# Packed dt projection with a fold matmul, and the SSD state decay moved to the Pool engine

A Trainium2 kernel in raw Bass, reviewed for correctness before it was run.

## The reference

~~~python
import jax, jax.numpy as jnp
from jax import lax
import numpy as np
D_MODEL = 2048
BATCH = 1
SEQ = 1024
DEPTH = 1
D_MIX = D_MODEL
D_CONV = D_MIX // 2
CONV_GROUPS = 8
CONV_WIDTH = 31
D_SSD = D_MIX - D_CONV
SSD_HEAD_DIM = 64
SSD_HEADS = D_SSD // SSD_HEAD_DIM
SSD_GROUPS = 2
SSD_STATE = 128
SSD_CONV_WIDTH = 4
SSD_CHUNK = 128
SSD_XBC = D_SSD + 2 * SSD_GROUPS * SSD_STATE
D_IN_TOTAL = 2 * D_CONV + D_SSD + SSD_XBC + SSD_HEADS
N_EXPERTS = 32
N_EXPERT_GROUPS = 8
EXPERTS_PER_GROUP = N_EXPERTS // N_EXPERT_GROUPS
TOP_K = 2
D_EXPERT = 512
MOE_BLOCK = 128
EPS = 1e-6
kernel_name = "hymba_conformer_ssd_grouped_moe_adaln"
def rms_norm(x, w):
    xf = x.astype(jnp.float32)
    y = xf * lax.rsqrt(jnp.mean(xf * xf, axis=-1, keepdims=True) + EPS)
    return (y * w.astype(jnp.float32)).astype(x.dtype)
def modulate(h, shift, scale):
    return h * (1 + scale[:, None, :]) + shift[:, None, :]
def causal_depthwise_conv(x, w, b):
    k, ch = w.shape
    y = lax.conv_general_dilated(
        x, w[:, None, :].astype(x.dtype), window_strides=(1,),
        padding=((k - 1, 0),), dimension_numbers=("NWC", "WIO", "NWC"),
        feature_group_count=ch)
    return y + b.astype(x.dtype)
def conformer_conv_group(a, g, dw_w, dw_b, ln_w, ln_b):
    u = a * jax.nn.sigmoid(g)
    u = causal_depthwise_conv(u, dw_w, dw_b)
    bsz, seq, ch = u.shape
    uf = u.astype(jnp.float32).reshape(bsz, seq, CONV_GROUPS, ch // CONV_GROUPS)
    mu = jnp.mean(uf, axis=-1, keepdims=True)
    var = jnp.mean(jnp.square(uf - mu), axis=-1, keepdims=True)
    uf = ((uf - mu) * lax.rsqrt(var + EPS)).reshape(bsz, seq, ch)
    uf = uf * ln_w.astype(jnp.float32) + ln_b.astype(jnp.float32)
    return jax.nn.silu(uf).astype(a.dtype)
def segsum(a):
    cs = jnp.cumsum(a, axis=-1)
    diff = cs[..., :, None] - cs[..., None, :]
    t = a.shape[-1]
    mask = jnp.tril(jnp.ones((t, t), dtype=bool))
    return jnp.where(mask, diff, -jnp.inf)
def ssd_chunked_scan(x, dt, a, bm, cm):
    bsz, seq, nh, hp = x.shape
    ng, ns = bm.shape[-2:]
    r = nh // ng
    q = SSD_CHUNK
    nc = seq // q
    xd = (x.astype(jnp.float32) * dt[..., None]).reshape(bsz, nc, q, ng, r, hp)
    da = (dt * a).reshape(bsz, nc, q, ng, r).transpose(0, 3, 4, 1, 2)
    bm = bm.astype(jnp.float32).reshape(bsz, nc, q, ng, ns)
    cm = cm.astype(jnp.float32).reshape(bsz, nc, q, ng, ns)
    da_cs = jnp.cumsum(da, axis=-1)
    decay_in = jnp.exp(segsum(da))
    cb = jnp.einsum("bclgn,bcsgn->bcgls", cm, bm)
    y_diag = jnp.einsum("bcgls,bgrcls,bcsgrp->bclgrp", cb, decay_in, xd)
    decay_states = jnp.exp(da_cs[..., -1:] - da_cs)
    states = jnp.einsum("bclgn,bgrcl,bclgrp->bcgrpn", bm, decay_states, xd)
    chunk_decay = jnp.exp(da_cs[..., -1])
    def step(h, inp):
        s_c, d_c = inp
        return h * d_c[..., None, None] + s_c, h
    h0 = jnp.zeros((bsz, ng, r, hp, ns), jnp.float32)
    _, prev = lax.scan(step, h0, (states.transpose(1, 0, 2, 3, 4, 5),
                                  chunk_decay.transpose(3, 0, 1, 2)))
    prev = prev.transpose(1, 0, 2, 3, 4, 5)
    y_off = jnp.einsum("bclgn,bcgrpn,bgrcl->bclgrp", cm, prev, jnp.exp(da_cs))
    return (y_diag + y_off).reshape(bsz, seq, nh, hp)
def ssd_group(z, xbc, dt_raw, conv_w, conv_b, a_log, dt_bias, d_skip, norm_w):
    bsz, seq, _ = z.shape
    gn = SSD_GROUPS * SSD_STATE
    xbc = jax.nn.silu(causal_depthwise_conv(xbc, conv_w, conv_b))
    xs = xbc[..., :D_SSD].reshape(bsz, seq, SSD_HEADS, SSD_HEAD_DIM)
    bm = xbc[..., D_SSD:D_SSD + gn].reshape(bsz, seq, SSD_GROUPS, SSD_STATE)
    cm = xbc[..., D_SSD + gn:].reshape(bsz, seq, SSD_GROUPS, SSD_STATE)
    dt = jax.nn.softplus(dt_raw.astype(jnp.float32) + dt_bias.astype(jnp.float32))
    a = -jnp.exp(a_log.astype(jnp.float32))
    y = ssd_chunked_scan(xs, dt, a, bm, cm)
    y = y + d_skip.astype(jnp.float32)[:, None] * xs.astype(jnp.float32)
    y = y.reshape(bsz, seq, D_SSD) * jax.nn.silu(z.astype(jnp.float32))
    yg = y.reshape(bsz, seq, SSD_GROUPS, D_SSD // SSD_GROUPS)
    yg = yg * lax.rsqrt(jnp.mean(yg * yg, axis=-1, keepdims=True) + EPS)
    return (yg.reshape(bsz, seq, D_SSD) * norm_w.astype(jnp.float32)).astype(z.dtype)
def grouped_route(h2d, w_router, router_bias):
    t = h2d.shape[0]
    s = jax.nn.sigmoid((h2d @ w_router).astype(jnp.float32))
    s_sel = s + router_bias.astype(jnp.float32)
    grp = s_sel.reshape(t, N_EXPERT_GROUPS, EXPERTS_PER_GROUP)
    grp_score = jnp.sum(lax.top_k(grp, TOP_K)[0], axis=-1)
    best = jnp.argmax(grp_score, axis=-1)
    keep = jnp.arange(N_EXPERT_GROUPS)[None, :] == best[:, None]
    masked = jnp.where(keep[..., None], grp, -jnp.inf).reshape(t, N_EXPERTS)
    _, idx = lax.top_k(masked, TOP_K)
    gw = jnp.take_along_axis(s, idx, axis=-1)
    gw = gw / jnp.sum(gw, axis=-1, keepdims=True)
    return idx, gw
def routed_experts(h2d, idx, gw, w_gate, w_up, w_down):
    t, d = h2d.shape
    n_assign = t * TOP_K
    e_flat = idx.reshape(n_assign)
    tok_flat = jnp.arange(n_assign) // TOP_K
    g_flat = gw.reshape(n_assign)
    order = jnp.argsort(e_flat)
    e_sorted, tok_sorted, g_sorted = e_flat[order], tok_flat[order], g_flat[order]
    counts = jnp.bincount(e_flat, length=N_EXPERTS)
    starts = jnp.cumsum(counts) - counts
    padded = ((counts + MOE_BLOCK - 1) // MOE_BLOCK) * MOE_BLOCK
    pends = jnp.cumsum(padded)
    pstarts = pends - padded
    dest = pstarts[e_sorted] + (jnp.arange(n_assign) - starts[e_sorted])
    n_blocks = n_assign // MOE_BLOCK + N_EXPERTS
    buf = jnp.zeros((n_blocks * MOE_BLOCK, d), h2d.dtype).at[dest].set(h2d[tok_sorted])
    block_expert = jnp.minimum(
        jnp.searchsorted(pends, jnp.arange(n_blocks) * MOE_BLOCK, side="right"),
        N_EXPERTS - 1)
    def expert_block(args):
        xb, e = args
        hb = jax.nn.silu(xb @ w_gate[e]) * (xb @ w_up[e])
        return hb @ w_down[e]
    out = lax.map(expert_block, (buf.reshape(n_blocks, MOE_BLOCK, d), block_expert))
    out = out.reshape(n_blocks * MOE_BLOCK, d)
    contrib = out[dest] * g_sorted[:, None].astype(out.dtype)
    return jnp.zeros((t, d), h2d.dtype).at[tok_sorted].add(contrib)
def hybrid_layer(x, c_act, w_mod, b_mod, norm1_w, w_in, conv_dw_w, conv_dw_b,
                 conv_ln_w, conv_ln_b, ssd_conv_w, ssd_conv_b, a_log, dt_bias,
                 d_skip, ssd_norm_w, w_out, norm2_w, w_router, router_bias,
                 w_gate, w_up, w_down):
    bsz, seq, d = x.shape
    mod = c_act @ w_mod + b_mod
    sh1, sc1, g1, sh2, sc2, g2 = jnp.split(mod, 6, axis=-1)
    h = modulate(rms_norm(x, norm1_w), sh1, sc1)
    proj = h @ w_in
    cuts = [D_CONV, 2 * D_CONV, 2 * D_CONV + D_SSD, 2 * D_CONV + D_SSD + SSD_XBC]
    conv_a, conv_g, z, xbc, dt_raw = jnp.split(proj, cuts, axis=-1)
    y_conv = conformer_conv_group(conv_a, conv_g, conv_dw_w, conv_dw_b, conv_ln_w, conv_ln_b)
    y_ssd = ssd_group(z, xbc, dt_raw, ssd_conv_w, ssd_conv_b, a_log, dt_bias, d_skip, ssd_norm_w)
    mix = jnp.concatenate([y_conv, y_ssd], axis=-1) @ w_out
    x = x + g1[:, None, :] * mix
    h = modulate(rms_norm(x, norm2_w), sh2, sc2).reshape(bsz * seq, d)
    idx, gw = grouped_route(h, w_router, router_bias)
    y = routed_experts(h, idx, gw, w_gate, w_up, w_down).reshape(bsz, seq, d)
    return x + g2[:, None, :] * y
def setup_inputs(seed: int = 0) -> dict:
    key = jax.random.key(seed)
    ks = jax.random.split(key, 26)
    f32 = jnp.float32
    n = lambda k, s, sc: jax.random.normal(k, s, f32) * sc
    gn = SSD_GROUPS * SSD_STATE
    dt0 = jnp.exp(jax.random.uniform(ks[13], (DEPTH, SSD_HEADS), f32)
                  * (np.log(0.1) - np.log(1e-3)) + np.log(1e-3))
    return {
        "x": n(ks[0], (BATCH, SEQ, D_MODEL), 1.0),
        "c": n(ks[1], (BATCH, D_MODEL), 1.0),
        "w_mod": n(ks[2], (DEPTH, D_MODEL, 6 * D_MODEL), 0.5 * D_MODEL ** -0.5),
        "b_mod": n(ks[3], (DEPTH, 6 * D_MODEL), 0.02),
        "norm1_w": 1.0 + n(ks[4], (DEPTH, D_MODEL), 0.02),
        "w_in": n(ks[5], (DEPTH, D_MODEL, D_IN_TOTAL), D_MODEL ** -0.5),
        "conv_dw_w": n(ks[6], (DEPTH, CONV_WIDTH, D_CONV), CONV_WIDTH ** -0.5),
        "conv_dw_b": n(ks[7], (DEPTH, D_CONV), 0.02),
        "conv_ln_w": 1.0 + n(ks[8], (DEPTH, D_CONV), 0.02),
        "conv_ln_b": n(ks[9], (DEPTH, D_CONV), 0.02),
        "ssd_conv_w": n(ks[10], (DEPTH, SSD_CONV_WIDTH, SSD_XBC), SSD_CONV_WIDTH ** -0.5),
        "ssd_conv_b": n(ks[11], (DEPTH, SSD_XBC), 0.02),
        "a_log": jnp.log(jax.random.uniform(ks[12], (DEPTH, SSD_HEADS), f32, 1.0, 16.0)),
        "dt_bias": dt0 + jnp.log(-jnp.expm1(-dt0)),
        "d_skip": 1.0 + n(ks[14], (DEPTH, SSD_HEADS), 0.02),
        "ssd_norm_w": 1.0 + n(ks[15], (DEPTH, D_SSD), 0.02),
        "w_out": n(ks[16], (DEPTH, D_MIX, D_MODEL), D_MIX ** -0.5),
        "norm2_w": 1.0 + n(ks[17], (DEPTH, D_MODEL), 0.02),
        "w_router": n(ks[18], (D_MODEL, N_EXPERTS), D_MODEL ** -0.5),
        "router_bias": n(ks[19], (N_EXPERTS,), 0.01),
        "w_gate": n(ks[20], (DEPTH, N_EXPERTS, D_MODEL, D_EXPERT), D_MODEL ** -0.5),
        "w_up": n(ks[21], (DEPTH, N_EXPERTS, D_MODEL, D_EXPERT), D_MODEL ** -0.5),
        "w_down": n(ks[22], (DEPTH, N_EXPERTS, D_EXPERT, D_MODEL), D_EXPERT ** -0.5),
        "final_norm_w": 1.0 + n(ks[23], (D_MODEL,), 0.02),
    }
def reference(x, c, w_mod, b_mod, norm1_w, w_in, conv_dw_w, conv_dw_b, conv_ln_w,
              conv_ln_b, ssd_conv_w, ssd_conv_b, a_log, dt_bias, d_skip, ssd_norm_w,
              w_out, norm2_w, w_router, router_bias, w_gate, w_up, w_down,
              final_norm_w):
    c_act = jax.nn.silu(c)
    for i in range(DEPTH):
        x = hybrid_layer(x, c_act, w_mod[i], b_mod[i], norm1_w[i], w_in[i],
                         conv_dw_w[i], conv_dw_b[i], conv_ln_w[i], conv_ln_b[i],
                         ssd_conv_w[i], ssd_conv_b[i], a_log[i], dt_bias[i],
                         d_skip[i], ssd_norm_w[i], w_out[i], norm2_w[i],
                         w_router, router_bias, w_gate[i], w_up[i], w_down[i])
    return rms_norm(x, final_norm_w)
_drawn_inputs = setup_inputs
def setup_inputs(seed=0):
    import zlib
    import numpy as np
    out = dict(_drawn_inputs(seed))
    spreads = {}
    factors = {'norm1_w': 3.723,
     'conv_dw_b': 13.842,
     'conv_ln_w': 21.635,
     'conv_ln_b': 23.286,
     'ssd_conv_b': 10.229,
     'd_skip': 51.264,
     'ssd_norm_w': 18.681,
     'final_norm_w': 8.13,
     'norm2_w': 4.422}
    for name, (base, spread) in spreads.items():
        noise = np.random.default_rng([zlib.crc32(name.encode()), seed]).standard_normal(out[name].shape)
        drawn = base * np.exp(spread * noise) if base else spread * noise
        out[name] = __import__('jax').numpy.asarray(drawn.astype(out[name].dtype))
    for name, factor in factors.items():
        out[name] = (out[name] * factor).astype(out[name].dtype)
    return out
~~~

## The kernel before

This version passed the check below.

Parts that the change does not touch are left out, as marked.

~~~python
from contextlib import ExitStack
import numpy as np
import concourse.bass as bass
from concourse import mybir
F32 = mybir.dt.float32
U32 = mybir.dt.uint32
I32 = mybir.dt.int32
F32R = mybir.dt.float32r
ALU = mybir.AluOpType
ACT = mybir.ActivationFunctionType
X = mybir.AxisListType.X
ds = bass.ds
P = 128
D = 2048
KT = D // P
SEQ = 1024
TT = SEQ // P
DC = 1024
DS = 1024
CT = DC // P
TAPS = 31
STAPS = 4
XBC = DS + 4 * P
XT = XBC // P
H = 16
HD = 64
COL_G, COL_Z, COL_XBC, COL_DT = DC, 2 * DC, 2 * DC + DS, 2 * DC + DS + XBC
E = 32
G = 8
FE = 512
FT = FE // P
BLK = 64
EG = E // G
PACK, SHIFT = 4, 6
MAX_ITEMS = 2 * SEQ // BLK + E - 1
NI = MAX_ITEMS + 3
NONE = 8192
EPS = 1e-6
BIG = 1e30
V_TAP, V_CB, V_LNW, V_LNB, V_STAP, V_SB, V_SNW, V_D, NV = 0, 31, 32, 33, 34, 38, 39, 40, 41
# ... lines 41 to 47 left out
def hybrid_layer(nc, x, c, w_mod, b_mod, norm1_w, w_in, conv_dw_w, conv_dw_b, conv_ln_w, conv_ln_b,
# ... lines 49 to 53 left out
    def scratch(name, shape, dt=F32):
        return nc.dram_tensor(name, shape, dt, kind="Internal").ap()
# ... lines 56 to 67 left out
    def sem(name):
        assert name not in sems
        sems[name] = nc.alloc_semaphore(name=name)
# ... lines 71 to 75 left out
    def sb(stack, name, shape, dt=F32):
        return stack.enter_context(nc.sbuf_tensor(name, shape, dt))
# ... lines 78 to 81 left out
    with top:
        ps = top.enter_context(nc.psum_tensor("ps", [P, 8 * 512], F32))
# ... lines 84 to 104 left out
        NA, NB = CT, XT // 3
        EARLY, LATE, CHUNKS = 5, 6, 7
        MOD_COLS = (2 * D, 4 * D, 3 * D, 5 * D)
        with ExitStack() as st:
# ... lines 109 to 137 left out
            rstd = sb(st, "rstd", [P, TT])
            dsk = sb(st, "dsk", [P, H])
            xin = nc.alloc_sbuf_tensor_at("xin", [P, TT, D], F32, offset=hh_at)
            wmA = nc.alloc_sbuf_tensor_at("wmA", [P, 4, 1024], F32, offset=slot_at)
            wmB = nc.alloc_sbuf_tensor_at("wmB", [P, 4, 1024], F32, offset=hh_at + 12 * SEQ * 4)
            wmC = nc.alloc_sbuf_tensor_at("wmC", [P, 1, 1024], F32, offset=u_at)
            wmD = nc.alloc_sbuf_tensor_at("wmD", [P, 3, 1024], F32, offset=wil_at)
            mrows = nc.alloc_sbuf_tensor_at("mrows", [P, 512], F32, offset=u_at + 4096)
            junk = nc.alloc_sbuf_tensor_at("junk", [P, D], mybir.dt.bfloat16, offset=sq_at)
            vrow = nc.alloc_sbuf_tensor_at("vrow", [V_D, XBC], F32, offset=acc_at)
            mrow = nc.alloc_sbuf_tensor_at("mrow", [3 * KT, P], F32, offset=acc_at + XBC * 4)
            htmp = (acc, dd, sq)
            vcur = sb(st, "vcur", [P, NV])
            vcur3 = sb(st, "vcur3", [P, 3, NV])
            meanr = nc.alloc_sbuf_tensor_at("meanr", [P, P], F32R, offset=mean_at)
            wdh = nc.alloc_sbuf_tensor_at("wdh", [P, KT, H], F32R, offset=sq_at)
            wdl = nc.alloc_sbuf_tensor_at("wdl", [P, KT, H], F32R, offset=sq_at + KT * H * 4)
            wdt = dd[:, 5 * TT * H:5 * TT * H + KT * H].rearrange("p (t h) -> p t h", h=H)
            dtb = sb(st, "dtb", [P, H])
            acol = sb(st, "acol", [P, H])
            s_const = sem("const_ready")
            s_cl, s_ml3, s_vrow, s_vz = sem("c_loaded"), sem("mod_rows_loaded"), sem("vrow_loaded"), sem("vrow_zeroed")
            s_cact = sem("c_activated")
            s_x = [sem(f"x_loaded{j}") for j in range(TT)]
            s_wm = [sem(f"wmod_loaded{q}") for q in range(12)]
            s_mv, s_mrow, s_zb, s_pick = sem("wmod_summed"), sem("mod_rows_copied"), sem("sum_banks_zeroed"), sem("pick_ready")
            s_mr, s_ahi, s_alo, s_shi, s_slo = (sem("mean_rounded"), sem("conv_rounded"), sem("conv_low_ready"),
                                                sem("squares_rounded"), sem("squares_low_ready"))
            s_std, s_sqd, s_xn, s_xtr, s_rst = (sem("x_std"), sem("x_squared"), sem("x_normed"),
                                                sem("x_transposed"), sem("x_rstd"))
            s_xea, s_xed = sem("x_evacuated_by_scalar"), sem("x_evacuated_by_vector")
            s_mcol, s_vtr, s_colv, s_mods = sem("mod_columns"), sem("vecs_transposed"), sem("mod_rows_read"), sem("mods_ready")
            dx = [dd[:, TT * H * n:TT * H * (n + 1)].rearrange("p (j h) -> p j h", h=H) for n in range(8)]
            s_da, s_cs0, s_csr, s_cse, s_cst, s_dcs = (sem("da_ready"), sem("cs_summed"), sem("cs_copied"), sem("cs_exp_ready"),
                                                       sem("cs_stored"), sem("dt_decayed"))
            s_w = [sem(f"w_in_loaded{s}") for s in range(3)]
            s_wr, s_wsp = sem("w_in_rounded"), [sem(f"w_in_split{s}") for s in range(3)]
            s_wu = [sem(f"w_in_used{s}") for s in range(3)]
            s_mt, s_mh, s_hl, s_wdr, s_wds = (sem("h_modulated"), sem("h_rounded"), sem("h_split"),
                                              sem("w_dt_rounded"), sem("w_dt_split"))
            mslot = [wm2[:, 0, :], wm2[:, 1, :], u[:, TAPS - 1:]]
# ... lines 179 to 202 left out
            NPART = 4
            PT = KT // NPART
            PW = PT * P
            WM_SLOTS = [0, 1, 2, 3, 4, 5, 6, 7, 0, 1, 2, 3, 4, 0, 1, 2] + [(3, 4, 8, 9, 10, 11, 0, 1, 2)[n % 9] for n in range(3 * KT)]
# ... lines 207 to 218 left out
            EVAC_BY_VECTOR = (0, 1, 5, 7)
# ... lines 220 to 242 left out
            s_wo = [nc.alloc_semaphore(name=f"w_out_loaded{q}") for q in range(3)]
# ... lines 244 to 264 left out
            BANK_Y, BANK_O, BANK_X, BANK_C, BANK_T = 0, 1024, 2048, 3072, 3584
# ... lines 266 to 277 left out
            def heads(a):
                return a.rearrange("p (h d) -> p h d", d=HD)
            def per_head(a, j):
                return a[:, j, :, None].broadcast_to((P, H, HD))
            def toks(part, g, j):
# ... lines 283 to 287 left out
            def ssd_sync(sp):
                def load(j):
# ... lines 290 to 295 left out
                    if j >= 3:
                        sp.wait_ge(s_yo, j - 2)
                    if j > 0:
                        sp.dma_start(xc[:, j % 3, :, :], xbc_d[:, :, cols].rearrange("a p n -> p a n")).then_inc(s_ch[j % 3], 16)
# ... lines 300 to 304 left out
                LAST = xbc_tile(XT - 1)
# ... lines 306 to 328 left out
            def pe_x(pe, j):
                pe.wait_ge(s_hst, j + 1)
                if j == 0:
                    pe.wait_ge(s_x5, 16)
# ... lines 333 to 357 left out
            def pe_off(pe, j):
                pe.wait_ge(s_hst, j + 1)
                pe.wait_ge(s_a, j)
                for g in range(2):
                    last = pe.matmul(ps[:, BANK_O + 512 * g:BANK_O + 512 * g + 512], xc[:, j % 3, 10 + g, :],
                                     hst[:, 8 * g:8 * g + 8, :].rearrange("p h d -> p (h d)"), start=True, stop=True)
                last.then_inc(s_yo, 1)
            def pe_states(pe, j):
                pe.wait_ge(s_xdd, j + 1)
# ... lines 367 to 405 left out
            def ssd_scalar(act):
                def copy_z(j):
                    act.wait_ge(s_zt, j + 1)
                    if j >= 2:
                        act.wait_ge(s_yz, j - 1)
                    act.activation(zt[:, j % 2, :], ps[:, BANK_X:BANK_X + DS], ACT.Copy).then_inc(s_zc, 1)
                def copy_b(j):
                    act.wait_ge(s_cbp, j + 1)
                    if j >= 2:
                        act.wait_ge(s_st, j - 1)
                    act.activation(btok[:, j % 2, :, :].rearrange("p g n -> p (g n)"),
                                   ps[:, BANK_C + 2 * P:BANK_C + 4 * P], ACT.Copy).then_inc(s_bt, 1)
                def decay(j, g):
                    if g == 0:
                        act.wait_ge(s_csb[j % 3], 16 * (j // 3) + 16)
                        if j >= 3:
                            act.wait_ge(s_yo, j - 2)
                    for h in range(8 * g, 8 * g + 8):
                        ins = act.activation(ee[:, j % 3, h, :], csb[:, j % 3, h, :], ACT.Relu, scale=-1.0,
# ... lines 425 to 437 left out
                def round_y(j, g):
                    act.wait_ge(s_ytr, 2 * j + g + 1)
                    act.activation(toks(0, g, j), tiles(ps[:, BANK_T:BANK_T + 512]), ACT.Copy).then_inc(s_hi, 1)
                act.wait_ge(s_wu[2], 2 * (NA + NB))
                for g in range(2):
# ... lines 443 to 466 left out
            def ssd_vector(dve):
# ... lines 468 to 478 left out
                def x_dt(j):
                    dve.wait_ge(s_xt, j + 1)
                    dve.wait_ge(s_xdd, j)
                    dve.tensor_tensor(xd[:], heads(ps[:, BANK_X:BANK_X + DS]), per_head(dtt, j), ALU.mult).then_inc(s_xd, 1)
                def lower(j, g):
                    dve.wait_ge(s_hi, 2 * j + g + 1)
                    dve.tensor_tensor(toks(1, g, j), tiles(ps[:, BANK_T:BANK_T + 512]), toks(0, g, j).bitcast(F32),
                                      ALU.subtract).then_inc(s_lo, 1)
                dve.wait_ge(s_wu[2], 2 * (NA + NB))
                dve.memset(hst[:], 0.0).then_inc(s_hst, 1)
                for q in range(CT):
                    dve.tensor_scalar(diagd[:, q, :], ident[:], vecs[:, q, V_D:V_D + 1], None, ALU.mult).then_inc(s_dg, 1)
                mask(0)
                x_dt(0)
                mask(1)
                for j in range(TT):
                    y = yt[:, j % 2, :]
                    dve.wait_ge(s_yo, j + 1)
                    dve.tensor_tensor(heads(y), heads(ps[:, BANK_O:BANK_O + DS]), per_head(ecs, j), ALU.mult).then_inc(s_a, 1)
                    if j + 1 < TT:
                        dve.wait_ge(s_hst, j + 1)
                        dve.tensor_tensor(hst[:], hst[:], per_head(elast, j), ALU.mult).then_inc(s_b, 1)
                    dve.wait_ge(s_a, j + 1)
                    dve.tensor_tensor(y, y, ps[:, BANK_Y:BANK_Y + DS], ALU.add).then_inc(s_ysm, 1)
                    if j + 1 < TT:
                        dve.wait_ge(s_st, j + 1)
                        dve.wait_ge(s_b, j + 1)
                        dve.tensor_tensor(hst[:], hst[:], heads(ps[:, BANK_X:BANK_X + DS]), ALU.add).then_inc(s_hst, 1)
                    if j > 0:
                        lower(j - 1, 0)
                    if j + 1 < TT:
                        x_dt(j + 1)
                    dve.wait_ge(s_ysm, j + 1)
                    dve.wait_ge(s_zc, j + 1)
                    dve.tensor_tensor(y, y, zt[:, j % 2, :], ALU.mult).then_inc(s_yz, 1)
                    if j + 2 < TT:
                        mask(j + 2)
# ... lines 516 to 530 left out
            with nc.Block() as block:
# ... lines 532 to 574 left out
                def _(pool):
                    pool.memset(vrow[:], 0.0).then_inc(s_vz, 1)
                    pool.memset(ident[:], 0.0).then_inc(s_const, 1)
                    pool.memset(ones[:], 1.0).then_inc(s_const, 1)
                    pool.memset(tri[:], 1.0).then_inc(s_const, 1)
# ... lines 580 to 596 left out
                    for r in range(CHUNKS * KT):
                        m, turn = mod_slot(r)
                        if r % KT == 1 and r > KT:
                            store_mod(r // KT - 1)
                        if r == EARLY * NA + 2:
                            pool.wait_ge(s_conv, NA)
                        if turn > 0:
                            pool.wait_ge(s_wm2u[m], turn)
                        pool.dma_start(mslot[m], wm2_v[:, r % KT, mod_col(r):mod_col(r) + 1024]).then_inc(s_wm2[m], 16)
                    store_mod(CHUNKS - 1)
                    pool.wait_ge(s_wu[2], 2 * (NA + NB))
                    for j in range(TT):
                        pool.wait_ge(s_xd, j + 1)
                        if j > 0:
                            pool.wait_ge(s_st, j)
                        pool.tensor_tensor(xdd[:], xd[:], per_head(decs, j), ALU.mult).then_inc(s_xdd, 1)
                def tile_done(eng, r, it):
                    if isinstance(it, int) and it == 0:
                        eng.wait_ge(s_wu[r], 2)
                        return
                    k = 2 * r + 1
                    eng.wait_ge(s_wu[k % 3], 2 * it + k // 3 + 1)
                def round_w(act, k, it):
                    s = k % 3
                    act.wait_ge(s_w[s], 32 * it + 16 * (k // 3) + 16)
                    act.wait_ge(s_wu[s], 2 * it + k // 3)
                    act.activation(wih[:, s, :, :], wraw_i[:, s, :, :], ACT.Copy).then_inc(s_wr, 1)
                def split_w(dve, k, it):
                    s = k % 3
                    dve.wait_ge(s_wr, 6 * it + k + 1)
                    dve.tensor_tensor(wil[:, s, :, :], wraw_i[:, s, :, :], wih[:, s, :, :].bitcast(F32),
                                      ALU.subtract).then_inc(s_wsp[s], 1)
                def proj(pe, r, it, halves=(0, 1)):
                    for q in halves:
# ... lines 631 to 678 left out
                def _(pe):
# ... lines 680 to 700 left out
                    for j in range(TT):
# ... lines 702 to 715 left out
                        if j == TT - 2:
# ... lines 717 to 722 left out
                            pe.transpose(ps[:, xt_bank(4 * TT):xt_bank(4 * TT) + 3 * KT], mrow[:],
                                         ident[0:3 * KT, 0:3 * KT]).then_inc(s_vtr, 1)
                    pe.wait_ge(s_pick, 1)
                    mod_columns(0)
# ... lines 727 to 741 left out
                        proj(pe, 1, it)
                        pe_mean(pe, it, split)
                        pe.wait_ge(s_z, it)
                        proj(pe, 2, it, halves=(0,))
                        pe_var(pe, it, split)
                        proj(pe, 2, it, halves=(1,))
                    pe.wait_ge(s_mr, 1)
                    with pe.Fori(1, NA) as it:
                        three(it, True)
                    three(NA, False)
                    def dt_proj():
                        pe.wait_ge(s_wds, 1)
                        pe.wait_ge(s_sd, NA)
                        for h in range(2):
                            for t in range(KT):
                                for n, (w, x_) in enumerate(((wdh, hh), (wdl, hh), (wdh, hl))):
                                    last = pe.matmul(ps[0:H, 3072 + 512 * h:3584 + 512 * h], w[:, t, :],
                                                     x_[:, t, 512 * h:512 * h + 512], start=(t == 0 and n == 0),
                                                     stop=(t == KT - 1 and n == 2))
                        last.then_inc(s_dtp, 1)
                    def dt_columns():
                        pe.wait_ge(s_dtc, 1)
                        for j in range(TT):
                            last = pe.transpose(ps[:, 3584 + j * H:3584 + (j + 1) * H], sq[0:H, j * P:(j + 1) * P], ident[0:H, 0:H])
                        last.then_inc(s_dtt, 1)
                    def da_sums():
                        pe.wait_ge(s_da, 1)
                        rhs = da[:].rearrange("p j h -> p (j h)")
                        pe.matmul(ps[:, 3072:3200], tri[:], rhs, start=True, stop=True)
                        pe.matmul(ps[:, 3200:3328], ones[:], rhs, start=True, stop=True)
                        pe.matmul(ps[:, 3328:3456], rhs, tri[:], start=True, stop=True).then_inc(s_cs0, 1)
                    for n in range(3, XT):
                        if n == 6:
                            dt_proj()
                        if n == 8:
                            dt_columns()
                        if n == 11:
                            da_sums()
                        pe.wait_ge(s_pad, n - 2)
                        proj(pe, n % 3, n // 3 + NA)
                    ssd_tensor(pe)
                def act_square(act, n, split=True):
                    act.wait_ge(s_d, n)
                    act.wait_ge(s_ys, 16 * (n - 1))
                    act.activation(sq[:], dd[:], ACT.Square).then_inc(s_sq, 1)
                    if split:
                        act.wait_ge(s_sq, n)
                        act.activation(stat_hi[:], sq[:], ACT.Copy).then_inc(s_shi, 1)
                def act_round_conv(act, n):
                    act.wait_ge(s_conv, n)
                    act.wait_ge(s_var, n - 1)
                    act.activation(stat_hi[:], acc[:], ACT.Copy).then_inc(s_ahi, 1)
                def act_sd(act, n):
                    act.wait_ge(s_var, n)
                    act.activation(sq[:], ps[:, 3072:4096], ACT.Sqrt, bias=epsc[:]).then_inc(s_sd, 1)
                def act_finish(act, n, tile):
                    act.wait_ge(s_nrm, n)
                    act.activation(sq[:], dd[:], ACT.Silu, scale=vecs[:, tile, V_LNW:V_LNW + 1].rearrange("p a b -> p (a b)"),
                                   bias=vecs[:, tile, V_LNB:V_LNB + 1].rearrange("p a b -> p (a b)")).then_inc(s_y, 1)
                    act.wait_ge(s_y, n)
                    act.dma_start(ycv_d[tile, :, :].rearrange("a p n -> (a p) n"), sq[:]).then_inc(s_ys, 16)
                def act_gates(act, it):
                    tile_done(act, 0, it)
# ... lines 805 to 812 left out
                def act_pad(act, r, it):
                    tile_done(act, r, it + NA)
                    act.wait_ge(s_cb, 3 * it + r)
                    act.activation(xpad[:, STAPS - 1:], ps[:, 1024 * r:1024 * r + 1024], ACT.Copy).then_inc(s_pad, 1)
                def act_xbc(act, r, it):
                    n = 3 * it + r
# ... lines 819 to 824 left out
                def _(act):
# ... lines 826 to 852 left out
                    def round_h(t):
                        act.wait_ge(s_mt, t + 1)
                        act.activation(hh[:, t, :], htmp[t % 3][:], ACT.Copy).then_inc(s_mh, 1)
                    for t in range(KT):
                        if t == 8:
# ... lines 858 to 883 left out
                    act.wait_ge(s_const, 9)
                    act.activation(meanr[:], ones[:], ACT.Copy, scale=1.0 / P).then_inc(s_mr, 1)
                    act_gates(act, 0)
                    conv_step(0, first=True)
                    with act.Fori(1, NA - 1) as it:
                        conv_step(it)
                    conv_step(NA - 1, last=True)
                    act.wait_ge(s_zs, 16 * NA)
                    round_w(act, 0, NA + 1)
                    act_square(act, NA, split=False)
                    round_w(act, 1, NA + 1)
                    act_sd(act, NA)
                    act_finish(act, NA, ds(NA - 1, 1))
                    act.dma_start(wdt, wi_v[:, :, COL_DT:COL_DT + H], allow_slow_non_contiguous=True).then_inc(s_dtl, 16)
                    round_w(act, 2, NA + 1)
                    act_xbc(act, 0, 0)
                    act_pad(act, 1, 0)
                    act.wait_ge(s_ys, 16 * NA)
                    act.wait_ge(s_dtl, 48)
                    act.activation(wdh[:], wdt, ACT.Copy).then_inc(s_wdr, 1)
                    act.activation(acol[:], acol[:], ACT.Exp).then_inc(s_de, 1)
                    act_xbc(act, 1, 0)
                    round_w(act, 3, NA + 1)
                    act_pad(act, 2, 0)
                    act_xbc(act, 2, 0)
                    for i in range(1, NB):
                        more = i + 1 < NB
                        if i > 1:
                            round_w(act, 3, NA + i)
                        act_pad(act, 0, i)
                        if i == 2:
                            act.wait_ge(s_dtp, 1)
                            act.activation(sq[0:H, :], ps[0:H, 3072:4096], ACT.Copy).then_inc(s_dtc, 1)
                        round_w(act, 4, NA + i)
                        act_xbc(act, 0, i)
                        round_w(act, 5, NA + i)
                        act_pad(act, 1, i)
                        if more:
                            round_w(act, 0, NA + i + 1)
                        if i == 2:
                            act.wait_ge(s_dx, 1)
                            act.activation(dx[1], dx[1], ACT.Exp).then_inc(s_de, 1)
                        act_xbc(act, 1, i)
                        if more:
                            round_w(act, 1, NA + i + 1)
                        if not more:
                            act.wait_ge(s_csr, 3)
                            act.dma_start(cst_d[:, :], dx[5].rearrange("p j h -> p (j h)")).then_inc(s_cst, 16)
                            act.activation(dx[7], dx[6], ACT.Exp).then_inc(s_cse, 1)
                            act.wait_ge(s_dcs, 1)
                            act.activation(dx[1], dx[1], ACT.Exp).then_inc(s_cse, 1)
                            act.activation(dx[0], dx[0], ACT.Exp).then_inc(s_cse, 1)
                        act_pad(act, 2, i)
                        if i == 2:
# ... lines 938 to 946 left out
                def dve_centre(dve, n):
                    dve.wait_ge(s_mean, n)
                    dve.wait_ge(s_y, n - 1)
                    dve.tensor_tensor(dd[:], acc[:], ps[:, 3072:4096], ALU.subtract).then_inc(s_d, 1)
                    dve.wait_ge(s_d, n)
                def dve_low(dve, src, lo, n, rounded, done):
                    dve.wait_ge(rounded, n)
                    dve.tensor_tensor(lo[:], src[:], stat_hi[:].bitcast(F32), ALU.subtract).then_inc(done, 1)
                def dve_norm(dve, order, n):
                    dve.wait_ge(s_sd, n)
                    order(dve.reciprocal(sq[:], sq[:]))
                    dve.tensor_tensor(dd[:], dd[:], sq[:], ALU.mult).then_inc(s_nrm, 1)
                def dve_gate(dve, order, it):
                    order(dve.tensor_copy(vcur[:], vecs[:, ds(it, 1), :].rearrange("p a n -> p (a n)")))
# ... lines 961 to 1045 left out
                def _(dve):
# ... lines 1047 to 1050 left out
                    def mods(part):
                        cols = slice(PT * part, PT * part + PT)
                        both = ps[:, sum_bank(part):sum_bank(part) + 2 * PT].rearrange("p (a v) -> p v a", v=2)
                        dve.wait_ge(s_mcol, part + 1)
                        for v, dst in enumerate((sh1, sc1)):
                            dve.tensor_tensor(dst[:, cols], both[:, v, :], colv[:, v, cols], ALU.add).then_inc(s_mods, 1)
                        dve.wait_ge(s_mods, 3 * part + 2)
                        dve.scalar_tensor_tensor(out=sc1[:, cols], in0=sc1[:, cols], scalar=1.0, in1=colv[:, 2, cols],
                                                 op0=ALU.add, op1=ALU.mult).then_inc(s_mods, 1)
                        dve.wait_ge(s_mods, 3 * part + 3)
                    def mod_rows(part):
                        dve.wait_ge(s_mv, KT // 2 * (part + 1))
                        dve.wait_ge(s_mcol, part)
                        dve.tensor_copy(mrows[:], ps[:, sum_bank(part):sum_bank(part) + PW]).then_inc(s_mrow, 1)
                    def modulate(t):
                        if t >= 3:
                            dve.wait_ge(s_hl, t - 2)
                        dve.tensor_scalar(htmp[t % 3][:], hT[:, t, :], sc1[:, t:t + 1], sh1[:, t:t + 1],
                                          ALU.mult, ALU.add).then_inc(s_mt, 1)
                    def split_h(t):
                        dve.wait_ge(s_mh, t + 1)
                        dve.tensor_tensor(hl[:, t, :], htmp[t % 3][:], hh[:, t, :].bitcast(F32), ALU.subtract).then_inc(s_hl, 1)
                    dve.wait_ge(s_const, 9)
                    dve.tensor_tensor(pick[:], ident[:, 0:64:32], ident[:, 64:128:32], ALU.add).then_inc(s_pick, 1)
                    dve.memset(ps[:, sum_bank(0):sum_bank(0) + PW], 0.0).then_inc(s_zb, 1)
                    def scale_x(g):
                        rstd_x(g)
                        dve.wait_ge(s_rst, g + 1)
                        for j in range(4 * g, 4 * g + 4):
                            dve.tensor_scalar(xin[:, j, :], xin[:, j, :], rstd[:, j:j + 1], None, ALU.mult).then_inc(s_xn, 1)
                    scale_x(0)
                    evacuate_x(dve, dve.tensor_copy, 0, s_xed)
                    evacuate_x(dve, dve.tensor_copy, 1, s_xed)
                    scale_x(1)
                    evacuate_x(dve, dve.tensor_copy, 5, s_xed)
                    evacuate_x(dve, dve.tensor_copy, 7, s_xed)
                    dve.wait_ge(s_vtr, 1)
                    dve.tensor_copy(vecs[:, :, 0:V_D], ps[:, 3584:3584 + XT * V_D].rearrange("p (a b) -> p a b", b=V_D)).then_inc(s_colv, 1)
                    for r in range(2):
# ... lines 1090 to 1154 left out
                    def cs_copies():
                        dve.wait_ge(s_cs0, 1)
                        flat = lambda a: a.rearrange("p j h -> p (j h)")
                        dve.tensor_copy(flat(dx[5]), ps[:, 3328:3456]).then_inc(s_csr, 1)
                        dve.tensor_copy(flat(dx[6]), ps[:, 3072:3200]).then_inc(s_csr, 1)
                        dve.tensor_copy(flat(dx[0]), ps[:, 3200:3328]).then_inc(s_csr, 1)
                        dve.wait_ge(s_csr, 3)
                        dve.tensor_tensor(dx[1], dx[0], dx[6], ALU.subtract).then_inc(s_dcs, 1)
                    orderc = Order(dve, o_p1c)
                    v, e, w, l, m = dx[0:5]
                    dve_xbc(dve, orderb, 0, 0)
                    split_w(dve, 2, NA + 1)
                    for row in late_rows(0)[3:]:
                        dve_mod(dve, row)
                    dve_xbc(dve, orderb, 1, 0)
                    split_w(dve, 3, NA + 1)
                    dve.wait_ge(s_wdr, 1)
                    dve.tensor_tensor(wdl[:], wdt, wdh[:].bitcast(F32), ALU.subtract).then_inc(s_wds, 1)
                    dve_xbc(dve, orderb, 2, 0)
                    for i in range(1, NB):
                        more = i + 1 < NB
                        if i > 1:
                            split_w(dve, 3, NA + i)
                        orderb(dve.tensor_copy(vcur3[:], vecs[:, xbc_tile(3 * i):xbc_tile(3 * i) + 3, :]))
                        split_w(dve, 4, NA + i)
                        dve_xbc(dve, orderb, 0, i)
                        split_w(dve, 5, NA + i)
                        if more:
                            split_w(dve, 0, NA + i + 1)
                        if i == 2:
                            dt_input()
                        dve_xbc(dve, orderb, 1, i)
                        if i == 2:
# ... lines 1188 to 1194 left out
                        if i == 2:
                            dt_finish()
                    dve.wait_ge(s_cse, 2)
                    ssd_vector(dve)
        ph01.close()
# ... lines 1200 to 1205 left out
        with ExitStack() as st:
# ... lines 1207 to 1235 left out
            BANK_L = 3072
            HT = TT // 2
            HALF = 4 * KT
            PIECES = 2 * HALF
# ... lines 1240 to 1245 left out
            SUMS = (6, 11, 17, 26, 35, 44)
            LOADS = (0, 10, 15, 24, 33, 42)
# ... lines 1248 to 1270 left out
            KORD = list(range(CT, 2 * CT)) + list(range(CT))
            EARLIER = [(i, b) for b in range(2) for i in range(3)] + [(3, 0), (3, 1)] + [(i, 2) for i in range(HT)]
            EARLIER_AT = [HALF + n for n in (44, 45, 46, 47, 48, 49, 51, 52, 53, 54, 55, 56)]
# ... lines 1274 to 1298 left out
            GATE, UP = 0, 1
            HALF_ROW = D // 2
# ... lines 1301 to 1306 left out
            NSLOT = 22
            NP = 8 + FT
            SLOT = [4, 5, 6, 7, 12, 13, 14, 15, 20, 21, 16, 17, 18, 19, 0, 1, 2, 3, 10, 11, 8, 9]
# ... lines 1310 to 1330 left out
            KB = 1024
            ring = place("ring", [P, NSLOT, D], F32, 0)
            LAST_FREE = NP * (E - 1) - (NSLOT - NP)
# ... lines 1334 to 1353 left out
            TEMP_END = NSLOT * 8 + 17
# ... lines 1355 to 1417 left out
            with nc.Block() as block:
# ... lines 1419 to 1449 left out
                def logit_fold(pe, j):
# ... lines 1451 to 1456 left out
                    src = lgt[:] if j < HT else lgl[:, j - HT, :]
                    pe.matmul(ps[:, lcols(j):lcols(j) + E], src, fold[:], start=True, stop=True).then_inc(s_lg, 1)
                def block_end(eng, b, j):
                    if j < HT - 1:
# ... lines 1461 to 1498 left out
                def transpose_hidden(pe, j):
                    pe.wait_ge(s_hb, j + 1)
                    v = hb[:].rearrange("p (c t) -> p t c", t=2)
                    for t in range(2):
                        pe.transpose(ps[:, BANK_H + 512 * t:BANK_H + 512 * t + P], v[:, t, :], ident[:]).then_inc(s_hbt, 1)
                @block.sync
                def _(sp):
# ... lines 1506 to 1664 left out
                def _(pe):
                    for g in range(PIECES):
# ... lines 1667 to 1693 left out
                        if g == HALF + 1:
                            pe.wait_ge(s_mcl, 80)
                            pe.wait_ge(s_rc, 4)
                            pe.transpose(ps[:, 3072:3072 + 5 * KT], mcol[0:5 * KT, :], ident[0:5 * KT, 0:5 * KT]).then_inc(s_mct, 1)
                        if g == HALF + 7:
                            pe.wait_ge(s_wrs, 2)
                            pe.matmul(ps[:, 3584:4096], ones[:], flat(wrb[:]), start=True, stop=True).then_inc(s_cm, 1)
                        for j in range(HT):
                            if g in (xt_piece(j), xt_piece(j) + 1):
# ... lines 1703 to 1730 left out
                    pe.matmul(ps[:, 0:TT * E], tris[:], rhs, start=True, stop=True)
                    pe.matmul(ps[:, 512:512 + TT * E], ones[:], rhs, start=True, stop=True).then_inc(s_pre, 1)
                    pe.wait_ge(s_hot, 1)
                    for a in range(2 * TT):
# ... lines 1735 to 1759 left out
                def _(act):
# ... lines 1761 to 1780 left out
                    def evacuate(j, q):
# ... lines 1782 to 1790 left out
                        act.activation(x1T_tile(j)[:, 512 * q:512 * q + 512], ps[:, tbank(g):tbank(g) + 512],
                                       ACT.Copy).then_inc(s_xe, 1)
                    def norm_tile(j):
                        act.wait_ge(s_rst2, j // HT + 1)
# ... lines 1795 to 1802 left out
                    for g in range(PIECES):
                        act.wait_ge(s_wo[g % 3], 16 * (g // 3) + 16)
                        if g >= 3:
                            act.wait_ge(s_wou, g - 2)
                        act.activation(woh[:, g % 3, :], wraw_o[:, g % 3, :], ACT.Copy).then_inc(s_wor, 1)
                        if g + 2 < CT:
                            act.dma_start(landing(g + 2), ycv_d[g + 2, :, :]).then_inc(s_yl[g + 2], 16)
# ... lines 1810 to 1813 left out
                        for c in range(6):
# ... lines 1815 to 1820 left out
                            if c >= 2 and g == SUMS[c] + 4:
                                act.wait_ge(s_row, c + 1)
                                at = 2048 + 1024 * (c % 2)
                                act.activation(mslot[0:1, :], ps[0:1, at:at + 1024], ACT.Copy).then_inc(s_rc, 1)
                                act.wait_ge(s_rc, c - 1)
                                v, h = (c - 2) // 2, c % 2
# ... lines 1827 to 1843 left out
                        for j in range(HT):
                            if g == xt_piece(j) + 7:
                                act.wait_ge(s_ll, j + 1)
                                if j > 0:
                                    act.wait_ge(s_lg, j)
                                act.activation(lgt[:], ps[:, BANK_L:BANK_L + P], ACT.Copy).then_inc(s_lc, 1)
                        if g == HALF + 63:
                            act.wait_ge(s_ll, HT + 1)
                            act.activation(lgl[:].rearrange("p j m -> p (j m)"), ps[:, BANK_L:BANK_L + HT * P], ACT.Copy).then_inc(s_lc, 1)
                        if g - 3 in EARLIER_AT:
                            i2, b2 = EARLIER[EARLIER_AT.index(g - 3)]
# ... lines 1855 to 1868 left out
                    act.wait_ge(s_g2, 1)
                    act.activation(g2row[:], ps[:, BANK_G2:BANK_G2 + HALF_ROW], ACT.Copy).then_inc(s_g2, 1)
                    act.wait_ge(s_tab, 1)
                    act.dma_start(nitems_d[:, :], nit[0:1, :]).then_inc(s_its, 16)
# ... lines 1873 to 1902 left out
                def _(dve):
# ... lines 1904 to 1996 left out
                    for g in range(PIECES):
                        b = g // KT - 1
                        dve.wait_ge(s_wor, g + 1)
                        dve.tensor_tensor(wol[:, g % 3, :], wraw_o[:, g % 3, :], woh[:, g % 3, :].bitcast(F32),
                                          ALU.subtract).then_inc(s_wos, 1)
                        if 1 <= g <= CT:
                            t = g - 1
# ... lines 2004 to 2022 left out
                        if g == 2:
                            dve.tensor_reduce(fold[:], ident[:].rearrange("p (g e) -> p e g", e=E), X, ALU.add).then_inc(s_fold, 1)
                        if g == HALF + 4:
                            columns()
# ... lines 2027 to 2115 left out
                    NT = SEQ // BLK
# ... lines 2117 to 2130 left out
                    ROW, NBLK, FIRST = range(3)
# ... lines 2132 to 2222 left out
_INS = ["x", "c", "w_mod", "b_mod", "norm1_w", "w_in", "conv_dw_w", "conv_dw_b", "conv_ln_w", "conv_ln_b",
        "ssd_conv_w", "ssd_conv_b", "a_log", "dt_bias", "d_skip", "ssd_norm_w", "w_out", "norm2_w",
        "w_router", "router_bias", "w_gate", "w_up", "w_down", "final_norm_w"]
_OUT = (1, SEQ, D)
def kernel(**inputs):
# ... lines 2228 to 2231 left out
    for name in _INS:
        a = np.ascontiguousarray(inputs[name])
        arrays[f"in_{name}_dram"] = a
        args.append(nc.dram_tensor(f"in_{name}_dram", a.shape, mybir.dt.from_np(a.dtype), kind="ExternalInput").ap())
    args.append(nc.dram_tensor("out_0_dram", _OUT, F32, kind="ExternalOutput").ap())
# ... lines 2237 to 2240 left out
~~~

## The change

The dt projection keeps the rounded and residual halves of its weights side by side in one 32-column stationary operand, so each K tile takes two matmuls instead of three. The two row groups are then summed by a small matmul against a folded identity, which also turns the result into token columns as the old transposes did. In the chunked scan, the per-chunk decay of the running state `hst` moves from the Vector engine to the Pool engine, so that Vector has one less large operation on every chunk but the last.

~~~diff
--- before.py
+++ after.py
@@ -149,13 +149,14 @@
             htmp = (acc, dd, sq)
             vcur = sb(st, "vcur", [P, NV])
             vcur3 = sb(st, "vcur3", [P, 3, NV])
             meanr = nc.alloc_sbuf_tensor_at("meanr", [P, P], F32R, offset=mean_at)
-            wdh = nc.alloc_sbuf_tensor_at("wdh", [P, KT, H], F32R, offset=sq_at)
-            wdl = nc.alloc_sbuf_tensor_at("wdl", [P, KT, H], F32R, offset=sq_at + KT * H * 4)
+            wd = nc.alloc_sbuf_tensor_at("wd", [P, KT, 2 * H], F32R, offset=sq_at)
+            wdh, wdl = wd[:, :, 0:H], wd[:, :, H:2 * H]
             wdt = dd[:, 5 * TT * H:5 * TT * H + KT * H].rearrange("p (t h) -> p t h", h=H)
             dtb = sb(st, "dtb", [P, H])
             acol = sb(st, "acol", [P, H])
+            dfold = sb(st, "dfold", [P, H])
             s_const = sem("const_ready")
             s_cl, s_ml3, s_vrow, s_vz = sem("c_loaded"), sem("mod_rows_loaded"), sem("vrow_loaded"), sem("vrow_zeroed")
             s_cact = sem("c_activated")
             s_x = [sem(f"x_loaded{j}") for j in range(TT)]
@@ -494,11 +495,8 @@
                 for j in range(TT):
                     y = yt[:, j % 2, :]
                     dve.wait_ge(s_yo, j + 1)
                     dve.tensor_tensor(heads(y), heads(ps[:, BANK_O:BANK_O + DS]), per_head(ecs, j), ALU.mult).then_inc(s_a, 1)
-                    if j + 1 < TT:
-                        dve.wait_ge(s_hst, j + 1)
-                        dve.tensor_tensor(hst[:], hst[:], per_head(elast, j), ALU.mult).then_inc(s_b, 1)
                     dve.wait_ge(s_a, j + 1)
                     dve.tensor_tensor(y, y, ps[:, BANK_Y:BANK_Y + DS], ALU.add).then_inc(s_ysm, 1)
                     if j + 1 < TT:
                         dve.wait_ge(s_st, j + 1)
@@ -609,8 +607,13 @@
                         pool.wait_ge(s_xd, j + 1)
                         if j > 0:
                             pool.wait_ge(s_st, j)
                         pool.tensor_tensor(xdd[:], xd[:], per_head(decs, j), ALU.mult).then_inc(s_xdd, 1)
+                        if j + 1 < TT:
+                            pool.wait_ge(s_cse, 3)
+                            pool.wait_ge(s_yo, j + 1)
+                            pool.wait_ge(s_hst, j + 1)
+                            pool.tensor_tensor(hst[:], hst[:], per_head(elast, j), ALU.mult).then_inc(s_b, 1)
                 def tile_done(eng, r, it):
                     if isinstance(it, int) and it == 0:
                         eng.wait_ge(s_wu[r], 2)
                         return
@@ -753,17 +756,18 @@
                         pe.wait_ge(s_wds, 1)
                         pe.wait_ge(s_sd, NA)
                         for h in range(2):
                             for t in range(KT):
-                                for n, (w, x_) in enumerate(((wdh, hh), (wdl, hh), (wdh, hl))):
-                                    last = pe.matmul(ps[0:H, 3072 + 512 * h:3584 + 512 * h], w[:, t, :],
+                                for n, x_ in enumerate((hh, hl)):
+                                    last = pe.matmul(ps[0:2 * H, 3072 + 512 * h:3584 + 512 * h], wd[:, t, :],
                                                      x_[:, t, 512 * h:512 * h + 512], start=(t == 0 and n == 0),
-                                                     stop=(t == KT - 1 and n == 2))
+                                                     stop=(t == KT - 1 and n == 1))
                         last.then_inc(s_dtp, 1)
                     def dt_columns():
                         pe.wait_ge(s_dtc, 1)
                         for j in range(TT):
-                            last = pe.transpose(ps[:, 3584 + j * H:3584 + (j + 1) * H], sq[0:H, j * P:(j + 1) * P], ident[0:H, 0:H])
+                            last = pe.matmul(ps[:, 3584 + j * H:3584 + (j + 1) * H], sq[0:2 * H, j * P:(j + 1) * P], dfold[0:2 * H, :],
+                                             start=True, stop=True)
                         last.then_inc(s_dtt, 1)
                     def da_sums():
                         pe.wait_ge(s_da, 1)
                         rhs = da[:].rearrange("p j h -> p (j h)")
@@ -899,9 +903,9 @@
                     act_xbc(act, 0, 0)
                     act_pad(act, 1, 0)
                     act.wait_ge(s_ys, 16 * NA)
                     act.wait_ge(s_dtl, 48)
-                    act.activation(wdh[:], wdt, ACT.Copy).then_inc(s_wdr, 1)
+                    act.activation(wdh, wdt, ACT.Copy).then_inc(s_wdr, 1)
                     act.activation(acol[:], acol[:], ACT.Exp).then_inc(s_de, 1)
                     act_xbc(act, 1, 0)
                     round_w(act, 3, NA + 1)
                     act_pad(act, 2, 0)
@@ -912,9 +916,9 @@
                             round_w(act, 3, NA + i)
                         act_pad(act, 0, i)
                         if i == 2:
                             act.wait_ge(s_dtp, 1)
-                            act.activation(sq[0:H, :], ps[0:H, 3072:4096], ACT.Copy).then_inc(s_dtc, 1)
+                            act.activation(sq[0:2 * H, :], ps[0:2 * H, 3072:4096], ACT.Copy).then_inc(s_dtc, 1)
                         round_w(act, 4, NA + i)
                         act_xbc(act, 0, i)
                         round_w(act, 5, NA + i)
                         act_pad(act, 1, i)
@@ -1070,8 +1074,9 @@
                     def split_h(t):
                         dve.wait_ge(s_mh, t + 1)
                         dve.tensor_tensor(hl[:, t, :], htmp[t % 3][:], hh[:, t, :].bitcast(F32), ALU.subtract).then_inc(s_hl, 1)
                     dve.wait_ge(s_const, 9)
+                    dve.tensor_tensor(dfold[:], ident[:, 0:H], ident[:, H:2 * H], ALU.add)
                     dve.tensor_tensor(pick[:], ident[:, 0:64:32], ident[:, 64:128:32], ALU.add).then_inc(s_pick, 1)
                     dve.memset(ps[:, sum_bank(0):sum_bank(0) + PW], 0.0).then_inc(s_zb, 1)
                     def scale_x(g):
                         rstd_x(g)
@@ -1168,9 +1173,9 @@
                         dve_mod(dve, row)
                     dve_xbc(dve, orderb, 1, 0)
                     split_w(dve, 3, NA + 1)
                     dve.wait_ge(s_wdr, 1)
-                    dve.tensor_tensor(wdl[:], wdt, wdh[:].bitcast(F32), ALU.subtract).then_inc(s_wds, 1)
+                    dve.tensor_tensor(wdl, wdt, wdh.bitcast(F32), ALU.subtract).then_inc(s_wds, 1)
                     dve_xbc(dve, orderb, 2, 0)
                     for i in range(1, NB):
                         more = i + 1 < NB
                         if i > 1:
~~~

## The check

The check is the build for the chip, then a run in the instruction-level simulator with its race detector on. The run must end, and the outputs must be finite and agree with the reference within bounds. The ways it can end:

A. it passes
B. a data race: two accesses to the same memory (SBUF, PSUM or DRAM) that nothing orders, a PSUM bank conflict among them
C. a semaphore race: a wait that different increments can meet, or an increment or clear that is not ordered with a wait and can change what the wait sees
D. deadlock or hang: instructions wait on each other for ever, whether the build finds the cycle, the simulator stops, or the run times out
E. NaN or inf turns up in an output or on the way
F. wrong values: finite, but they differ from the reference by more than the check allows
G. a read of memory that was never written or still holds another tile's data, or an access out of bounds
H. the build refuses the kernel: no space, an operand or instruction that the hardware rules do not allow, or a check of the builder such as low-precision accumulation
I. the chip stops the program with an error

## The review, before the run

**State decay on Pool.** The buffer is `hst`. Its accesses are now split over three engines.
- The DVE memset gives `s_hst` = 1, and each DVE add raises it by one, for 8 in total.
- Pool's multiply j waits for `s_yo` ≥ j+1, so `pe_off(j)` has finished reading. It also waits for `s_hst` ≥ j+1, so the memset or add j-1 has landed.
- DVE's add j waits for `dve.wait_ge(s_b, j + 1)`. Pool makes 7 increments, and the waits run from 1 to 7 under the same `j + 1 < TT` guard.
- `pe_off(j+1)` waits for `s_hst` ≥ j+2, which follows that add. The DVE wait that was removed protected only the operation that was removed.

**Decay factors.** ACT produces three `s_cse` increments, in the order `dx[7]`, `dx[1]`, `dx[0]`. Pool waits for all three before reading `elast`. `decs` still reaches Pool through `s_xd`, from a DVE that waited for `s_cse` ≥ 2.

**Deadlock.** Pool issues xdd(j), then decay(j), then xdd(j+1).
- Decay(j) needs `pe_off(j)`, which needs `s_hst` j+1 and `s_a` j. Neither depends on a later Pool operation.
- `pe_states(j)` needs xdd(j), which Pool issues before decay(j).
- xdd(j+1) needs `x_dt(j+1)`, which needs `pe_x(j+1)`, which waits for `s_hst` j+2. Decay(j) was therefore already a predecessor, and no cycle appears in either PE order of off and states.
- The last trip skips the decay, so Pool's final instruction is unchanged.

**Pool operands.** `hst` and `elast` are in SBUF, and the broadcast has the same form as the existing `xdd` multiply. No PSUM is touched.

**Packed weights.** `wd` takes 16·32·4 = 2048 bytes at `sq_at`, the same span as the two old tensors. ACT writes columns 0:16. DVE waits for `s_wdr` and writes 16:32. PE waits for `s_wds`. ACT overwrites `sq[0:2 * H, :]` only after `s_dtp`, when the matmuls reading `wd` are done.

**PSUM in the projection.** Output partitions 0:32 lie in the same quadrant as the old 0:16. Each bank gets one group, with `start` at t=0, n=0 and `stop` at t=15, n=1. The existing wait for `s_sd` ≥ NA still clears the banks' earlier reader.

**Fold.** `dfold[k, h]` is 1 at k=h and at k=16+h. With `sq[0:32, tokens]` stationary, the output is `sq[h] + sq[16+h]` in [128 tokens, 16 heads], the old transposed layout. Rows 0:16 hold wdh·(hh+hl) and rows 16:32 hold wdl·(hh+hl). The sum is the old value plus the small wdl·hl term, so precision does not fall. All 32 rows of `sq` and `dfold` are written. The eight outputs use disjoint columns of bank 7, and each is a complete start/stop group, so clearing written-bits between them loses no data, as the PSUM page of the Trainium skill explains. `da_sums` already does the same in bank 6.

**Least trust: `dfold`.** `dve.tensor_tensor(dfold[:], ident[:, 0:H], ident[:, H:2 * H], ALU.add)` has no increment of its own. The next DVE instruction writes `pick` and raises `s_pick`, and PE executes `pe.wait_ge(s_pick, 1)` long before `dt_columns`. PE also waits for the much later `s_wds`. With a strict FIFO Vector engine, a later completion covers the earlier write. No later DVE operation reads `dfold`, so the stale same-engine read that the Trainium skill's VectorE page warns about does not arise. A detector demanding a per-instruction signal would object. The ACT `decay` loop, which keeps `ins` over several head writes, suggests that one increment on the last is accepted.

**Build.** `dfold` adds 64 bytes per partition to a crowded allocation whose slack is not visible. `wdh.bitcast(F32)` acts on an access pattern, as other bitcasts here do. The matmul dtypes pair F32R with F32R and F32 with F32.

Chances: A 86, B 5, C 1, D 2, E 0.5, F 2, G 1, H 2, I 0.5.

Forecast: A

## The result

The version passed the check. It also gave the right result on a Trainium2 chip.

## Which parts matter

Each of these was run through the same check:

- the change without its part at lines 613 to 760 (from `def tile_done(eng, r, it):`) of the kernel before: deadlocked ("DeadlockException: Deadlock detected! / simulate(): machine quiescent with 22 timeline(s) still parked — deadlock: /   core 0 I-3103: parked on DeviceAcquire { device: Engine { engine: PE, component: WAIT_STAGE }, role: OTHER, parts: DeviceParts { mask: 65535, mode: 0 } }")
- the change without its part at lines 903 to 916 (from `act.activation(wdh[:], wdt, ACT.Copy).then_inc(s_wdr, 1)`) of the kernel before: read memory that it had not written, or went out of bounds ("RuntimeError: Attempt to read data for sbuf tensor sq (id: 29) accessed memory that's potentially conflicting with /   - wd_64 (line 153, ")

## Why

**The state update on three engines.** The order for each chunk j is a chain of semaphores.
- Pool's multiply comes after `pool.wait_ge(s_yo, j + 1)`, so the matmuls of `pe_off(j)` have read `hst`. It also comes after `pool.wait_ge(s_hst, j + 1)`, so the memset or the previous add has landed.
- DVE's add comes after `dve.wait_ge(s_b, j + 1)`.
- `pe_off(j + 1)` comes after `pe.wait_ge(s_hst, j + 1)` on its own trip, which that add satisfies.

Both sides stand under `if j + 1 < TT`, so seven increments of `s_b` meet waits for 1 to 7.

The first run with a part left out bears on this. Lines 613 to 760 hold two things: the new Pool multiply and the new `dt_proj` loop. Without the part, nothing shown raises `s_b`. DVE's multiply is removed elsewhere in the change and stays removed.

In code order, DVE reaches `dve.wait_ge(s_b, j + 1)` on trip j = 0 wanting 1, and no printed instruction can supply it. The add behind it would raise `s_hst` to 2. `pe_off(1)` and `pe_x(1)` both wait for that value. The run deadlocked. The message names one PE instruction in its wait stage; it does not say which wait, so the match to this chain is an inference. That run also put the old `dt_proj` back, and it stopped without judging that half.

**No cycle with Pool's older work.** Pool runs xdd(j), then the decay of chunk j, then xdd(j+1). Decay j needs `s_yo` and `s_hst` at j+1. PE gets there with `s_hst` j+1 and `s_a` j, and none of these depends on a later Pool instruction. Placing the decay before xdd(j) was not run.

**Decay factors.** Pool has its own `pool.wait_ge(s_cse, 3)`, which covers all three exponentials. The definition of `elast` lies in lines left out. Whether a wait for 2 would have failed was not run.

**The packed weights and the buffer they share.** `wd` lies at `sq_at`, over `sq`. It takes 16·32·4 = 2048 bytes per partition, which is the first 512 of the 1024 columns of `sq`. The fold matmul reads `sq[0:2 * H, j * P:(j + 1) * P]`, so rows 16 to 31 must be written as `sq` first. The ACT copy does so: `act.activation(sq[0:2 * H, :], ps[0:2 * H, 3072:4096], ACT.Copy)`. It follows `act.wait_ge(s_dtp, 1)`, when the readers of `wd` are done.

The second run decides here. With the copy back at `sq[0:H, :]`, the simulator refused a read of `sq` as conflicting with `wd_64` (line 153, the new allocation). The message as printed does not name the reading instruction; the fold matmul is the read that fits. The other line in that part, `wdh[:]` against `wdh`, names the same columns. One row range left at its old width is the small slip that breaks this area.

**Numbers.** Rows 0:16 of the projection hold wdh·(hh+hl), and rows 16:32 hold wdl·(hh+hl). `dfold` has a 1 at k = h and at k = 16+h, so the fold adds the two rows and delivers tokens by heads. The old three products are all present, plus wdl·hl. The eight fold outputs are complete groups on disjoint columns of one bank. A later `start` clears written-bits there but not data, as the Trainium skill's PSUM page states.

**`dfold` itself.** Its write carries no increment. PE is ordered behind it only through later DVE increments, the first being `s_pick`. The full version passed with the race detector on, so the check accepts this order. No run isolates it.

## On a chip

A simulator pass leaves open whether PE sees `dfold` complete on silicon, since only later increments of the same engine cover that write; this rests on the code. The chip run gave the right result, so nothing went wrong there in that run. The speed of the Pool multiply beside DVE instructions is not shown, and the Trainium skill's SBUF page says the two engines contend for a shared port pair when DVE runs in a 2-port mode, or has two SBUF inputs while Pool reads SBUF.

## The review in hindsight

The forecast of A was right. Two steps decided it. The first was the semaphore walk over `hst`, with the count "Pool makes 7 increments, and the waits run from 1 to 7". The deadlock with the Pool part left out agrees with it.

The second was the check that the reused buffer is fully written: "All 32 rows of `sq` and `dfold` are written." The run with the copy back at 16 rows failed exactly there. The review also gave the order against the weights' last readers, through `s_dtp`.

There is one flaw of emphasis. The review named `dfold` as the place of least trust. A place the runs showed to be fragile was the overlap of `wd` and `sq`, where the height of the copy must match the height of the fold's read. The review gave that match of heights a single sentence and did not work out that `wd` covers half the columns of `sq`.

## What to carry to other kernels

When an operation moves to another engine, check that its waits and its increment move too, and count the increments against every wait on that semaphore; here the version with the multiply gone from both engines deadlocked. When a result grows taller, follow the new height through every copy and read. If the buffer shares its bytes with an earlier tensor, rows that the copy misses still belong to that tensor in the shared bytes, and the simulator refuses a read of them like the fold matmul's.
